# A change to a kernel

A Trainium2 kernel in Tile. Each change is traced through the code before it is run; then its result is given, and at the end why.

## The reference

~~~python
import jax, jax.numpy as jnp
from jax import lax
import numpy as np
D_MODEL = 1024
BATCH = 1
SEQ = 1024
DEPTH = 1
D_RNN = 1024
RNN_HEADS = 16
RNN_HEAD_DIM = D_RNN // RNN_HEADS
CONV_WIDTH = 4
RG_C = 8.0
D_SGU = 1024
SGU_GROUPS = 8
SGU_GROUP_DIM = D_SGU // SGU_GROUPS
CHUNK = 128
IN_COLS = 2 * D_RNN + 2 * D_SGU + 2 * D_MODEL
SPLIT_POINTS = (D_RNN, 2 * D_RNN, 2 * D_RNN + D_SGU, 2 * D_RNN + 2 * D_SGU, 2 * D_RNN + 2 * D_SGU + D_MODEL)
D_FF = -(-8 * D_MODEL // (3 * 256)) * 256
EPS = 1e-6
kernel_name = "hybrid_rglru_chunked_sgu_gated_block"
def rms_norm(x, g):
    xf = x.astype(jnp.float32)
    y = xf * lax.rsqrt(jnp.mean(xf * xf, axis=-1, keepdims=True) + EPS)
    return (y * g.astype(jnp.float32)).astype(x.dtype)
def layer_norm(x, g, b):
    xf = x.astype(jnp.float32)
    mu = jnp.mean(xf, axis=-1, keepdims=True)
    var = jnp.mean(jnp.square(xf - mu), axis=-1, keepdims=True)
    y = (xf - mu) * lax.rsqrt(var + EPS)
    return (y * g.astype(jnp.float32) + b.astype(jnp.float32)).astype(x.dtype)
def causal_depthwise_conv(x, w, b):
    s = x.shape[1]
    xp = jnp.pad(x, ((0, 0), (CONV_WIDTH - 1, 0), (0, 0)))
    y = b
    for k in range(CONV_WIDTH):
        y = y + xp[:, k:k + s, :] * w[k]
    return y
def rg_lru(x, w_a, b_a, w_x, b_x, lam):
    bsz, s, _ = x.shape
    xh = x.reshape(bsz, s, RNN_HEADS, RNN_HEAD_DIM)
    r = jax.nn.sigmoid(jnp.einsum('bshd,hde->bshe', xh, w_a) + b_a).reshape(bsz, s, D_RNN)
    i = jax.nn.sigmoid(jnp.einsum('bshd,hde->bshe', xh, w_x) + b_x).reshape(bsz, s, D_RNN)
    log_a = -RG_C * r.astype(jnp.float32) * jax.nn.softplus(-lam.astype(jnp.float32))
    a = jnp.exp(log_a)
    gated_x = jnp.sqrt(-jnp.expm1(2.0 * log_a)) * (i * x).astype(jnp.float32)
    def combine(c1, c2):
        a1, b1 = c1
        a2, b2 = c2
        return a1 * a2, a2 * b1 + b2
    _, h = lax.associative_scan(combine, (a, gated_x), axis=1)
    return h.astype(x.dtype)
def chunked_sgu(u, v, ln_g, ln_b, w_s, b_s):
    bsz, s, _ = v.shape
    n_chunks = s // CHUNK
    v = layer_norm(v, ln_g, ln_b)
    vc = v.reshape(bsz, n_chunks, CHUNK, SGU_GROUPS, SGU_GROUP_DIM)
    causal = jnp.tril(jnp.ones((CHUNK, CHUNK), dtype=bool))
    w = jnp.where(causal[None], w_s, jnp.zeros_like(w_s))
    mixed = jnp.einsum('gts,bnsgd->bntgd', w, vc) + b_s.T[None, None, :, :, None]
    return u * mixed.reshape(bsz, s, D_SGU)
def setup_inputs(seed: int = 0) -> dict:
    key = jax.random.key(seed)
    ks = jax.random.split(key, 24)
    f32 = jnp.float32
    def nrm(k, shape, scale):
        return jax.random.normal(k, shape, f32) * scale
    a_c = jax.random.uniform(ks[10], (DEPTH, D_RNN), f32, 0.9, 0.999)
    p = a_c ** (1.0 / RG_C)
    rg_lambda = jnp.log(p) - jnp.log1p(-p)
    return {
        "x": nrm(ks[0], (BATCH, SEQ, D_MODEL), 1.0),
        "norm_mix_g": 1.0 + nrm(ks[1], (DEPTH, D_MODEL), 0.02),
        "w_in": nrm(ks[2], (DEPTH, D_MODEL, IN_COLS), D_MODEL ** -0.5),
        "conv_w": nrm(ks[3], (DEPTH, CONV_WIDTH, D_RNN), CONV_WIDTH ** -0.5),
        "conv_b": nrm(ks[4], (DEPTH, D_RNN), 0.01),
        "rg_wa": nrm(ks[5], (DEPTH, RNN_HEADS, RNN_HEAD_DIM, RNN_HEAD_DIM), RNN_HEAD_DIM ** -0.5),
        "rg_ba": nrm(ks[6], (DEPTH, RNN_HEADS, RNN_HEAD_DIM), 0.01),
        "rg_wx": nrm(ks[7], (DEPTH, RNN_HEADS, RNN_HEAD_DIM, RNN_HEAD_DIM), RNN_HEAD_DIM ** -0.5),
        "rg_bx": nrm(ks[8], (DEPTH, RNN_HEADS, RNN_HEAD_DIM), 0.01),
        "rg_lambda": rg_lambda,
        "sgu_ln_g": 1.0 + nrm(ks[11], (DEPTH, D_SGU), 0.02),
        "sgu_ln_b": nrm(ks[12], (DEPTH, D_SGU), 0.01),
        "sgu_ws": nrm(ks[13], (DEPTH, SGU_GROUPS, CHUNK, CHUNK), CHUNK ** -0.5),
        "sgu_bs": 1.0 + nrm(ks[14], (DEPTH, SGU_GROUPS, CHUNK), 0.02),
        "w_proj_a": nrm(ks[15], (DEPTH, D_RNN, D_MODEL), D_RNN ** -0.5),
        "w_proj_b": nrm(ks[16], (DEPTH, D_SGU, D_MODEL), D_SGU ** -0.5),
        "w_out": nrm(ks[17], (DEPTH, D_MODEL, D_MODEL), D_MODEL ** -0.5),
        "norm_ffn_g": 1.0 + nrm(ks[18], (DEPTH, D_MODEL), 0.02),
        "w_gate_up": nrm(ks[19], (DEPTH, D_MODEL, 2 * D_FF), D_MODEL ** -0.5),
        "w_down": nrm(ks[20], (DEPTH, D_FF, D_MODEL), D_FF ** -0.5),
        "norm_final_g": 1.0 + nrm(ks[21], (D_MODEL,), 0.02),
    }
def reference(x, norm_mix_g, w_in, conv_w, conv_b, rg_wa, rg_ba, rg_wx, rg_bx, rg_lambda,
              sgu_ln_g, sgu_ln_b, sgu_ws, sgu_bs, w_proj_a, w_proj_b, w_out,
              norm_ffn_g, w_gate_up, w_down, norm_final_g):
    for l in range(DEPTH):
        h = rms_norm(x, norm_mix_g[l])
        proj = h @ w_in[l]
        rnn_x, rnn_gate, sgu_u, sgu_v, gate_a, gate_b = jnp.split(proj, SPLIT_POINTS, axis=-1)
        rnn_x = causal_depthwise_conv(rnn_x, conv_w[l], conv_b[l])
        y_a = jax.nn.gelu(rnn_gate) * rg_lru(rnn_x, rg_wa[l], rg_ba[l], rg_wx[l], rg_bx[l], rg_lambda[l])
        y_b = chunked_sgu(jax.nn.gelu(sgu_u), jax.nn.gelu(sgu_v), sgu_ln_g[l], sgu_ln_b[l], sgu_ws[l], sgu_bs[l])
        merged = jax.nn.sigmoid(gate_a) * (y_a @ w_proj_a[l]) + jax.nn.sigmoid(gate_b) * (y_b @ w_proj_b[l])
        x = x + merged @ w_out[l]
        h = rms_norm(x, norm_ffn_g[l])
        g, u = jnp.split(h @ w_gate_up[l], 2, axis=-1)
        x = x + (jax.nn.silu(g) * u) @ w_down[l]
    return rms_norm(x, norm_final_g)
_first_inputs = setup_inputs
def setup_inputs(seed=0):
    import zlib
    import numpy as np
    out = dict(_first_inputs(seed))
    spreads = {}
    factors = {'norm_mix_g': 4.09,
     'conv_b': 10.852,
     'rg_ba': 64.0,
     'rg_bx': 64.0,
     'sgu_ln_g': 37.916,
     'sgu_ln_b': 64.0,
     'sgu_bs': 26.892,
     'norm_ffn_g': 15.495,
     'norm_final_g': 7.528}
    for name, (base, spread) in spreads.items():
        noise = np.random.default_rng([zlib.crc32(name.encode()), seed]).standard_normal(out[name].shape)
        drawn = base * np.exp(spread * noise) if base else spread * noise
        out[name] = __import__('jax').numpy.asarray(drawn.astype(out[name].dtype))
    for name, factor in factors.items():
        out[name] = (out[name] * factor).astype(out[name].dtype)
    return out
_narrow_inputs = setup_inputs
def setup_inputs(seed=0):
    out = dict(_narrow_inputs(seed))
    wider = {'conv_b': 3.31,
     'rg_ba': 4.71,
     'rg_bx': 4.9,
     'sgu_ln_g': 3.5,
     'sgu_ln_b': 4.22,
     'sgu_bs': 3.38,
     'norm_final_g': 3.09}
    for name, times in wider.items():
        mean = out[name].mean()
        out[name] = (mean + times * (out[name] - mean)).astype(out[name].dtype)
    return out
_drawn_inputs = setup_inputs
def setup_inputs(seed=0):
    import zlib
    import numpy as np
    out = dict(_drawn_inputs(seed))
    spreads = {}
    factors = {}
    for name, (base, spread) in spreads.items():
        noise = np.random.default_rng([zlib.crc32(name.encode()), seed]).standard_normal(out[name].shape)
        drawn = base * np.exp(spread * noise) if base else spread * noise
        out[name] = __import__('jax').numpy.asarray(drawn.astype(out[name].dtype))
    for name, factor in factors.items():
        out[name] = (out[name] * factor).astype(out[name].dtype)
    return out
~~~

## The kernel

This version passes the check below.

~~~python
from contextlib import ExitStack
import concourse.bass as bass
import concourse.tile as tile
from concourse import mybir
from concourse.masks import make_identity
from concourse._compat import with_exitstack
F32 = mybir.dt.float32
F32R = mybir.dt.float32r
AF = mybir.ActivationFunctionType
ALU = mybir.AluOpType
P = 128
T = 1024
D = 1024
NT = T // P
NK = D // P
HALF = 512
CONV = 4
GROUPS = 8
DFF = 2816
NF = DFF // P
CHUNKS = [(0, 2)] + [(k, 4) for k in range(2, NF, 4)]
NCH = len(CHUNKS)
EPS = 1e-6
RG_C = 8.0
PV = {}
_o = 0
for _name, _n in (("conv_w", 32), ("conv_b", 8), ("ba", 8), ("bx", 8), ("lam", 8), ("ln_g", 8), ("ln_b", 8)):
    PV[_name] = (_o, _o + _n)
    _o += _n
NPV = _o
RNN_X, RNN_GATE, SGU_U, SGU_V, GATE_A, GATE_B = 0, 8, 16, 24, 32, 40
def hs(h):
    return slice(h * HALF, (h + 1) * HALF)
def ts(t):
    return slice(t * P, (t + 1) * P)
@with_exitstack
def block_kernel(ctx: ExitStack, tc: tile.TileContext, a: dict, out: bass.AP):
    nc = tc.nc
    act, dve, pool, pe = nc.scalar, nc.vector, nc.gpsimd, nc.tensor
    const = ctx.enter_context(tc.tile_pool(name="const", bufs=1))
    slots = ctx.enter_context(tc.tile_pool(name="slots", bufs=7))
    wpool = ctx.enter_context(tc.tile_pool(name="wpool", bufs=2))
    psum = ctx.enter_context(tc.tile_pool(name="psum", bufs=8, space=bass.MemoryType.PSUM))
    dram = ctx.enter_context(tc.tile_pool(name="dram", bufs=1, space=bass.MemoryType.DRAM))
    small = ctx.enter_context(tc.tile_pool(name="small", bufs=4))
    def blocks(name):
        return [[dram.tile([P, 4, HALF], F32, name=f"{name}{h}{kh}") for kh in range(2)] for h in range(2)]
    ya_d, yb_d, mb_d = blocks("ya_d"), blocks("yb_d"), blocks("mb_d")
    sga_d = [dram.tile([P, T], F32, name=f"sga_d{f}") for f in range(NK)]
    sgb_d = [dram.tile([P, T], F32, name=f"sgb_d{f}") for f in range(NK)]
    mix_d = [dram.tile([P, GROUPS // 2, T], F32, name=f"mix_d{q}") for q in range(2)]
    ff_d = [dram.tile([P, nk, T], F32, name=f"ff_d{c}") for c, (_, nk) in enumerate(CHUNKS)]
    def ps(name):
        return psum.tile([P, HALF], F32, name=name, tag="ps")
    def slot(name, shape=(P, 4, 2, HALF), dt=F32R):
        return slots.tile(list(shape), dt, name=name, tag="s")
    def split(hi, lo, src, eng=None):
        act.activation(hi, src, AF.Copy)
        (eng or dve).tensor_sub(lo, src, hi.bitcast(F32))
    def mm3(o, lh, ll, rh, rl, start, stop, **kw):
        pe.matmul(o, lh, rh, start=start, stop=False, **kw)
        pe.matmul(o, lh, rl, start=False, stop=False, **kw)
        pe.matmul(o, ll, rh, start=False, stop=stop, **kw)
    clock = [0]
    due = {}
    def later(n, fn):
        due.setdefault(clock[0] + n, []).append(fn)
    def tick():
        clock[0] += 1
        for fn in due.pop(clock[0], []):
            fn()
    loads, queue, where, left, ready = [], [], {}, [], {}
    state = {"load": 0, "next": 0, "limit": 0}
    def enqueue(ld, key, make):
        where[key] = len(queue)
        left[ld] += 1
        queue.append((ld, key, make))
    def new_load(src, nk=4):
        loads.append([src, nk, None])
        left.append(0)
        return len(loads) - 1
    def start_loads():
        while state["load"] < len(loads) and (state["load"] < 2 or left[state["load"] - 2] == 0):
            ld = loads[state["load"]]
            ld[2] = wpool.tile([P, 4, HALF], F32, name=f"wraw{state['load']}", tag="wraw")
            nc.sync.dma_start(ld[2][:, :ld[1]], ld[0])
            state["load"] += 1
    def pump(upto):
        while state["next"] < min(upto, len(queue)):
            start_loads()
            ld, key, make = queue[state["next"]]
            ready[key] = make(loads[ld][2])
            left[ld] -= 1
            state["next"] += 1
        start_loads()
    def weight(key):
        i = where[key]
        pump(i + 1)
        pump(min(i + 1 + AHEAD, state["limit"]))
        return ready[key]
    def allow(n):
        state["limit"] = n
        pump(min(n, state["next"] + 1))
    def split_w(src, name):
        hl = wpool.tile([P, 2, HALF], F32R, name=name, tag="whl", bufs=8)
        split(hl[:, 0], hl[:, 1], src)
        return hl
    def plan_tm(name, src, nk, raws):
        for j in range(raws):
            ld = new_load(src[j], nk)
            for k in range(nk):
                key = (name, j * nk + k)
                enqueue(ld, key, lambda raw, k=k, key=key: split_w(raw[:, k], f"{key[0]}_{key[1]}"))
    LEFT = {"M1": "A11", "M2": "A12", "M3": "S4", "M4": "A22", "M5": "S1", "M6": "S2", "M7": "S3"}
    STEADY = ("M1", "M6", "M2", "M7", "M5", "M4", "M3")
    FIRST = ("M1", "M6", "M5", "M2", "M7", "M4", "M3")
    NORMED = ("M1", "M2", "M6", "M5", "M7", "M4", "M3")
    cur, postponed = {"misc": None}, []
    def plan(names, srcs, order=STEADY):
        lds = [new_load(s) for s in srcs]
        for m in order:
            for name, ld in zip(names, lds):
                def make(raw, name=name, m=m):
                    b11, b21, b12, b22 = (raw[:, i] for i in range(4))
                    if m == "M1":
                        return split_w(b11, f"{name}_b11")
                    if m == "M2":
                        return split_w(b21, f"{name}_b21")
                    if m == "M6":
                        dve.tensor_sub(b11, b12, b11)
                        dve.tensor_sub(b12, b22, b12)
                        ready[(name, "b22")] = split_w(b22, f"{name}_b22")
                        dve.tensor_sub(b22, b22, b11)
                        return split_w(b22, f"{name}_t2")
                    if m == "M7":
                        return split_w(b12, f"{name}_t3")
                    if m == "M5":
                        return split_w(b11, f"{name}_t1")
                    if m == "M4":
                        dve.tensor_sub(b21, b21, b22)
                        return split_w(b21, f"{name}_t4")
                    return ready[(name, "b22")]
                enqueue(ld, (name, m), make)
    def wino(name, ops, c11, c21, c12, c22, c21_dst=None, order=STEADY):
        t, done = {}, set()
        def u(n):
            t[n] = cur["misc"].tile([P, HALF], F32, name=f"{name}_{n}", tag="u", bufs=6)
            return t[n]
        def post(m):
            done.add(m)
            if m == "M1":
                act.activation(u("y1"), t["p1"], AF.Copy)
            elif m == "M2":
                c11(t["p1"])
            elif m == "M6":
                dve.tensor_add(u("u2"), t["y1"], t["p2"])
            elif m == "M7":
                dve.tensor_add(u("u3"), t["y1"], t["p2"])
            elif m == "M4":
                d = t["y1"] if c21_dst is None else c21_dst
                dve.tensor_add(d, t["y1"], t["p2"])
                c21(d)
            elif m == "M3":
                dve.tensor_add(t["u2"], t["u2"], t["p3"])
                c12(t["u2"])
            if m in ("M5", "M7") and {"M5", "M7"} <= done:
                dve.tensor_add(t["u3"], t["u3"], t["p3"])
                c22(t["u3"])
        for m in order:
            w = weight((name, m))
            x = ops[LEFT[m]]
            p = {"M1": "p1", "M2": "p1", "M6": "p2", "M7": "p2", "M4": "p2", "M5": "p3", "M3": "p3"}[m]
            start, stop = m in ("M1", "M6", "M5"), m in ("M2", "M4", "M3")
            if start:
                t[p] = ps(f"{name}_{p}")
            for k in range(4):
                mm3(t[p], w[:, 0, ts(k)], w[:, 1, ts(k)], x[:, k, 0], x[:, k, 1], start and k == 0,
                    stop and k == 3, skip_group_check=True)
            if cur["misc"] is None:
                postponed.append(lambda m=m: post(m))
            else:
                post(m)
            yield
    def run(*gens, hooks=()):
        gens, i = list(gens), 0
        while gens:
            for g in list(gens):
                try:
                    next(g)
                except StopIteration:
                    gens.remove(g)
                    continue
                tick()
                if i < len(hooks) and hooks[i] is not None:
                    hooks[i]()
                i += 1
    def operands(st, name):
        ops = {}
        (a11, a12), (a21, a22) = st
        def put(key, src, ks):
            if key not in ops:
                ops[key] = slot(f"{name}_{key}")
            for k in ks:
                split(ops[key][:, k, 0], ops[key][:, k, 1], src[:, k])
        def s2(ks):
            if "S2" not in ops:
                ops["S2"] = slot(f"{name}_S2")
            for k in ks:
                pool.tensor_sub(a11[:, k], a11[:, k], a21[:, k])
                s = cur["misc"].tile([P, HALF], F32, name=f"{name}_s2{k}", tag="u", bufs=6)
                pool.tensor_sub(s, a22[:, k], a11[:, k])
                split(ops["S2"][:, k, 0], ops["S2"][:, k, 1], s)
                pool.tensor_add(a21[:, k], a21[:, k], a22[:, k])
        def s4(ks):
            for k in ks:
                pool.tensor_sub(a12[:, k], a12[:, k], a22[:, k])
                pool.tensor_add(a12[:, k], a12[:, k], a11[:, k])
        lo, hi = (0, 1), (2, 3)
        def piece(fn, *x):
            return lambda: fn(*x)
        def both(*fns):
            return lambda: [fn() for fn in fns]
        res = [piece(put, "A11", a11, lo + hi), piece(s2, lo), piece(s2, hi)]
        for key, src in (("S1", a21), ("A12", a12), ("S3", a11), ("A22", a22), ("S4", a12)):
            for ks in (lo, hi):
                f = piece(put, key, src, ks)
                res.append(both(f, piece(s4, ks)) if key == "A22" else f)
        return ops, res
    AHEAD = 5
    for hf in range(2):
        plan_tm(f"wv{hf}", a["w_v"][2 * hf:2 * hf + 2], 4, 2)
    plan(["u0", "u1"], [a["w_u"][0], a["w_u"][1]], FIRST)
    IN = ["r0", "u2", "r1", "u3", "r2", "g0", "r3", "g1", "r4", "g2", "r5", "g3", "r6", "g4", "r7", "g5", "g6", "g7"]
    for n in IN:
        plan([n], [a[f"w_{n[0]}"][int(n[1])]])
    for n in "ba":
        plan([f"p{n}0", f"p{n}1"], [a[f"w_p{n}"][0], a[f"w_p{n}"][1]], FIRST)
        for q in (2, 3):
            plan([f"p{n}{q}"], [a[f"w_p{n}"][q]])
    for hf in range(2):
        plan_tm(f"wo{hf}", a["w_out"][2 * hf:2 * hf + 2], 4, 2)
    plan(["f0", "f1"], [a["w_gu"][0], a["w_gu"][1]], NORMED)
    for f in range(2, NF):
        plan([f"f{f}"], [a["w_gu"][f]])
    for c, (k, nk) in enumerate(CHUNKS):
        for hf in range(2):
            plan_tm(f"wd{c}{hf}", [a["w_down"][hf][:, k:k + nk]], nk, 1)
    pv = const.tile([P, NPV], F32, name="pv")
    eps_t = const.tile([P, 1], F32, name="eps_t")
    ident = const.tile([P, P], F32, name="ident")
    dve.memset(eps_t, EPS)
    make_identity(nc, ident)
    act.activation(small.tile([P, 1], F32, name="warm"), eps_t, AF.Sqrt)
    def par(name, f):
        o = PV[name][0] + f
        return pv[:, o:o + 1]
    def rstd_of(var, scale, name):
        s = small.tile([P, 4], F32, name=name, tag="rstd")
        dve.tensor_scalar(s[:, 0:1], var, scale, EPS, ALU.mult, ALU.add)
        act.activation(s[:, 1:2], var, AF.Sqrt, scale=scale, bias=eps_t)
        dve.reciprocal(s[:, 1:2], s[:, 1:2])
        dve.scalar_tensor_tensor(s[:, 2:3], s[:, 0:1], s[:, 1:2], s[:, 1:2], ALU.mult, ALU.mult)
        dve.tensor_scalar(s[:, 2:3], s[:, 2:3], -0.5, 1.5, ALU.mult, ALU.add)
        dve.tensor_mul(s[:, 3:4], s[:, 2:3], s[:, 1:2])
        return s[:, 3:4]
    def normed(dst, src, gain, name, halves=1):
        n = D // halves
        ssq = small.tile([P, 2], F32, name=f"{name}_ssq", tag="ssq")
        cols = [slice(i * n, (i + 1) * n) for i in range(halves)]
        for i, c in enumerate(cols):
            act.activation(dst[:, c], src[:, c], AF.Square, accum_out=ssq[:, i:i + 1])
        if halves == 2:
            dve.tensor_add(ssq[:, 0:1], ssq[:, 0:1], ssq[:, 1:2])
        r = rstd_of(ssq[:, 0:1], 1.0 / D, name)
        for c in cols:
            dve.scalar_tensor_tensor(dst[:, c], src[:, c], r, gain[:, c], ALU.mult, ALU.mult)
            yield c
    def transposed(src, name):
        res = []
        for q in range(2):
            tp = ps(f"{name}_t{q}")
            for j in range(4):
                pe.transpose(tp[:, ts(j)], src[:, ts(4 * q + j)], ident)
            res.append(tp.rearrange("p (j t) -> p j t", j=4))
        return res
    def tm_half(acc, name, A, t, ks, free=False):
        for k in ks:
            w = weight((name, k))
            x = A[t // 4][k // 4][:, k % 4, :, ts(t % 4)]
            mm3(acc, x[:, 0], x[:, 1], w[:, 0], w[:, 1], k == 0, k == NK - 1)
            if free:
                allow(state["limit"] + 1)
    state["limit"] = NK
    H = [[slot(f"h{h}{kh}") for kh in range(2)] for h in range(2)]
    tmp = slot("tmp", (P, 4, D), F32)
    with tc.tile_pool(name="phv", bufs=1) as wk:
        g_mix, hn = tmp[:, 3], tmp[:, 2]
        ws = wk.tile([P, GROUPS, 2, P], F32R, name="ws")
        shift = wk.tile([P, GROUPS, P], F32, name="shift")
        ones = wk.tile([P, P], F32R, name="ones")
        wraw = wk.tile([P, GROUPS, P], F32, name="ws_raw", tag="vn", bufs=2)
        bs_bc = wk.tile([P, GROUPS, P], F32, name="bs_bc", tag="vn", bufs=2)
        v0 = {}
        def x_norm(t):
            xt = tmp[:, t % 2]
            for c in ((slice(0, HALF), slice(HALF, D)) if t == 0 else (slice(0, D),)):
                nc.sync.dma_start(xt[:, c], a["x"][ts(t), c])
            if t == 0:
                nc.sync.dma_start(g_mix, a["norm_mix_g"].to_broadcast([P, D]))
                start_loads()
            if t == 1:
                nc.scalar.dma_start(pv, a["pv"])
                nc.scalar.dma_start(wraw, a["ws"])
                nc.scalar.dma_start(bs_bc, a["sgu_bs"].rearrange("a (g t) -> a g t", g=GROUPS)
                                    .to_broadcast([P, GROUPS, P]))
            for _ in normed(hn, xt, g_mix, f"rx{t}", 2 if t == 0 else 1):
                pass
        def x_fm(t):
            for kh, tp in enumerate(transposed(hn, f"hx{t}")):
                d = H[t // 4][kh][:, :, :, ts(t % 4)]
                split(d[:, :, 0], d[:, :, 1], tp)
        def gelu_v0(t, acc):
            v0[t] = wk.tile([P, HALF], F32, name=f"va{t}")
            act.activation(v0[t], acc, AF.Gelu_apprx_tanh)
        def ws_split():
            pool.affine_select(wraw, wraw, pattern=[[0, GROUPS], [1, P]], compare_op=ALU.is_ge, fill=0.0,
                               base=0, channel_multiplier=-1)
            act.activation(ones, ident, AF.Copy, scale=0.0, bias=1.0)
            split(ws[:, :, 0], ws[:, :, 1], wraw)
        def ws_sums():
            for q in range(2):
                rs = ps(f"rs{q}")
                pe.matmul(rs, ones, ws[:, 4 * q:4 * q + 4, 0], start=True, stop=False)
                pe.matmul(rs, ones, ws[:, 4 * q:4 * q + 4, 1], start=False, stop=True)
                for j in range(4):
                    g = 4 * q + j
                    dve.scalar_tensor_tensor(shift[:, g], rs[:, ts(j)], par("ln_b", g), bs_bc[:, g],
                                             ALU.mult, ALU.add)
        x_norm(0)
        x_fm(0)
        x_norm(1)
        prev = None
        for t in range(NT):
            acc = ps(f"pv0{t}")
            tm_half(acc, "wv0", H, t, range(NK), free=t == NT - 1)
            if t + 1 < NT:
                x_fm(t + 1)
            if t % 2:
                gelu_v0(t - 1, prev)
                gelu_v0(t, acc)
            if t + 2 < NT:
                x_norm(t + 2)
            if t == 2:
                ws_split()
            if t == 4:
                ws_sums()
            prev = acc
            tick()
        ops = {"A11": H[0][0], "A12": H[0][1], "A22": H[1][1], "S3": H[1][0]}
        ops["S1"], ops["S2"] = slot("h_S1"), slot("h_S2")
        def combine(eng, s, s2, x, y, sign, k):
            f = eng.tensor_add if sign > 0 else eng.tensor_sub
            f(s, x[:, k, 0].bitcast(F32), y[:, k, 0].bitcast(F32))
            f(s2, x[:, k, 1].bitcast(F32), y[:, k, 1].bitcast(F32))
            eng.tensor_add(s, s, s2)
        def s1_s2(i):
            k, s, s2 = i // 2, tmp[:, 2, :HALF], tmp[:, 2, HALF:]
            if i % 2 == 0:
                combine(pool, s, s2, H[1][0], H[1][1], 1, k)
                split(ops["S1"][:, k, 0], ops["S1"][:, k, 1], s)
            else:
                pool.tensor_sub(s, s, H[0][0][:, k, 0].bitcast(F32))
                pool.tensor_sub(s, s, H[0][0][:, k, 1].bitcast(F32))
                split(ops["S2"][:, k, 0], ops["S2"][:, k, 1], s)
        v1, stats, vn = {}, {}, {}
        def v_stats(t, acc):
            v1[t] = wk.tile([P, HALF], F32, name=f"vb{t}", tag="vb", bufs=2)
            act.activation(v1[t], acc, AF.Gelu_apprx_tanh)
            st = small.tile([P, 2, 6], F32, name=f"st{t}", tag="bnst")
            dve.bn_stats(st[:, 0], v0[t])
            dve.bn_stats(st[:, 1], v1[t])
            mv = small.tile([P, 2], F32, name=f"mv{t}", tag="bnmv")
            dve.bn_aggr(mv, st)
            stats[t] = mv
        def v_norm(t):
            mv = stats[t]
            r = rstd_of(mv[:, 1:2], 1.0, f"rv{t}")
            for src in (v0[t], v1[t]):
                dve.tensor_scalar(src, src, mv[:, 0:1], r, ALU.subtract, ALU.mult)
        def v_split(t):
            vn[t] = []
            for q, src in enumerate((v0[t], v1[t])):
                x = wk.tile([P, 2, HALF], F32R, name=f"vn{t}{q}", tag="vn", bufs=2)
                split(x[:, 0], x[:, 1], src)
                vn[t].append(x)
        def v_mix(t):
            for q, x in enumerate(vn[t]):
                mx = ps(f"mx{t}{q}")
                mt = wk.tile([P, 4, P], F32, name=f"mt{t}{q}", tag="mt", bufs=2)
                for j in range(4):
                    g = 4 * q + j
                    mm3(mx[:, ts(j)], x[:, 0, ts(j)], x[:, 1, ts(j)], ws[:, g, 0], ws[:, g, 1], True, True)
                for j in range(4):
                    act.activation(mt[:, j], mx[:, ts(j)], AF.Identity, scale=par("ln_g", 4 * q + j))
                pool.tensor_add(mt, mt, shift[:, 4 * q:4 * q + 4])
                nc.sync.dma_start(mix_d[q][:, :, ts(t)], mt)
        for t in range(NT):
            acc = ps(f"pv1{t}")
            if t == 0:
                state["limit"] = 2 * NK
            tm_half(acc, "wv1", H, t, range(NK), free=t == NT - 1)
            if t % 2:
                if t > 1:
                    v_mix(t - 2)
                v_stats(t - 1, prev)
                v_stats(t, acc)
                v_norm(t - 1)
                v_norm(t)
                v_split(t - 1)
            elif t:
                v_mix(t - 2)
                v_split(t - 1)
            s1_s2(t)
            prev = acc
            tick()
        state["limit"] = where[("wo0", NK - 1)] + 1
        res = {}
        def call(n, i):
            return lambda c: res[n][i](c)
        U = {n: wino(n, ops, *(call(n, i) for i in range(4)), order=FIRST) for n in ("u0", "u1")}
        def head(n):
            next(U[n])
            tick()
        head("u0")
        head("u1")
        v_mix(6)
        v_split(7)
        head("u0")
        head("u1")
        v_mix(7)
        head("u0")
        head("u1")
    def new_misc(name):
        cur["pool"] = tc.tile_pool(name=name, bufs=1, side="right")
        cur["misc"] = cur["pool"].__enter__()
    def end_misc():
        cur["pool"].__exit__(None, None, None)
        cur["misc"] = None
    def u_tile(name, tag="u"):
        return cur["misc"].tile([P, HALF], F32, name=name, tag=tag, bufs=6 if tag == "u" else 1)
    def load(dst, src):
        nc.sync.dma_start(dst, src)
    def store(dst, src):
        nc.sync.dma_start(dst, src)
    new_misc("misc1")
    with tc.tile_pool(name="phr", bufs=2) as wk:
        def u_out(q, h, j):
            g = 2 * q + j
            def fn(c):
                if q < 2:
                    m = wk.tile([P, HALF], F32, name=f"mix{g}{h}", tag=("th", "xc")[q])
                else:
                    m = u_tile(f"mix{g}{h}")
                load(m, mix_d[g // 4][:, g % 4, hs(h)])
                act.activation(c, c, AF.Gelu_apprx_tanh)
                y = m if h + j == 0 else c
                dve.tensor_mul(y, m, c)
                store(yb_d[h][g // 4][:, g % 4], y)
            return fn
        def u_outs(q):
            return [u_out(q, *x) for x in ((0, 0), (1, 0), (0, 1), (1, 1))]
        for q in range(2):
            res[f"u{q}"] = u_outs(q)
        for fn in postponed:
            fn()
        postponed.clear()
        ops["S4"] = slot("h_S4")
        def s3_s4(i):
            key, x, y = (("S3", ops["A11"], H[1][0]), ("S4", ops["A12"], ops["S2"]))[i // 4]
            k = i % 4
            s, s2 = (wk.tile([P, HALF], F32, name=f"{key}{n}{k}", tag=n) for n in ("gt0", "gt1"))
            combine(dve if i < 4 else pool, s, s2, x, y, -1, k)
            split(ops[key][:, k, 0], ops[key][:, k, 1], s)
        for i in range(4):
            s3_s4(i)
        run(U["u0"], U["u1"], hooks=[lambda: s3_s4(4), lambda: s3_s4(5), lambda: s3_s4(6), lambda: s3_s4(7)])
        lam = pv[:, slice(*PV["lam"])]
        sp = {n: small.tile([P, 8], F32, name=f"sp_{n}", bufs=1) for n in ("e", "z", "z2", "p", "m", "c4", "c8")}
        act.activation(sp["e"], lam, AF.Abs)
        act.activation(sp["e"], sp["e"], AF.Exp, scale=-1.0)
        dve.tensor_scalar(sp["z"], sp["e"], 2.0, None, ALU.add)
        dve.reciprocal(sp["z"], sp["z"])
        dve.tensor_mul(sp["z"], sp["z"], sp["e"])
        dve.tensor_mul(sp["z2"], sp["z"], sp["z"])
        dve.tensor_scalar(sp["p"], sp["z2"], 1.0 / 17, None, ALU.mult)
        for c in (15, 13, 11, 9, 7, 5, 3):
            dve.scalar_tensor_tensor(sp["p"], sp["p"], 1.0 / c, sp["z2"], ALU.add, ALU.mult)
        dve.scalar_tensor_tensor(sp["p"], sp["p"], 1.0, sp["z"], ALU.add, ALU.mult)
        dve.tensor_scalar(sp["m"], lam, -1.0, 0.0, ALU.mult, ALU.max)
        dve.scalar_tensor_tensor(sp["p"], sp["p"], 2.0, sp["m"], ALU.mult, ALU.add)
        dve.tensor_scalar(sp["c4"], sp["p"], RG_C / 2, None, ALU.mult)
        dve.tensor_scalar(sp["c8"], sp["p"], -RG_C, None, ALU.mult)
        def gate_pair(f):
            kept = []
            def out_(h, d, last=False):
                def fn(c):
                    kept.append((c, d[f][:, hs(h)], h == 0 and d is sga_d))
                    if last:
                        for c, to, in_psum in kept:
                            y = u_tile(f"sg{f}") if in_psum else c
                            act.activation(y, c, AF.Sigmoid)
                            store(to, y)
                return fn
            return wino(f"g{f}", ops, out_(0, sga_d), out_(1, sga_d), out_(0, sgb_d, True), out_(1, sgb_d))
        def rnn_pair(f):
            graw = wk.tile([P, 2, P], F32, name=f"graw{f}", tag="graw", bufs=1)
            load(graw, a["rg_w"][f])
            wg = wk.tile([P, 2, 2, P], F32R, name=f"wg{f}", tag="wg", bufs=1)
            split(wg[:, 0], wg[:, 1], graw)
            xr = wk.tile([P, CONV - 1 + T], F32, name=f"xr{f}", tag="xr", bufs=1)
            pool.memset(xr[:, :CONV - 1], 0.0)
            xc, xs, acc, r, i, q = {}, {}, {}, {}, {}, {}
            gg = wk.tile([P, 2, HALF], F32, name=f"gg{f}", tag="gg", bufs=1)
            pre = {}
            def conv(h, c):
                if h == 0:
                    act.activation(xr[:, CONV - 1:CONV - 1 + HALF], c, AF.Copy)
                o = xc[h] = wk.tile([P, HALF], F32, name=f"xc{f}{h}", tag="xc")
                act.activation(o, c, AF.Identity, scale=par("conv_w", CONV * f + CONV - 1), bias=par("conv_b", f))
                for k in range(CONV - 1):
                    dve.scalar_tensor_tensor(o, xr[:, h * HALF + k:h * HALF + k + HALF],
                                             par("conv_w", CONV * f + k), o, ALU.mult, ALU.add)
                later(1, lambda: parts(h))
                later(4, lambda: gates(h))
            def parts(h):
                xs[h] = wk.tile([P, 2, HALF], F32R, name=f"xs{f}{h}", tag="xs", bufs=1)
                split(xs[h][:, 0], xs[h][:, 1], xc[h])
            def gates(h):
                for n in range(2):
                    acc[h, n] = ps(f"pgt{f}{h}{n}")
                    mm3(acc[h, n], wg[:, 0, n], wg[:, 1, n], xs[h][:, 0], xs[h][:, 1], True, True)
                if h == 1:
                    later(1, sigmoids)
            def sigmoids():
                for h in range(2):
                    for n, d in enumerate((r, i)):
                        d[h] = wk.tile([P, HALF], F32, name=f"gt{f}{h}{n}", tag=f"gt{n}")
                        act.activation(d[h], acc[h, n], AF.Sigmoid, bias=par("bx" if n else "ba", f))
                later(1, decays)
            def decays():
                for h in range(2):
                    q[h] = wk.tile([P, HALF], F32, name=f"th{f}{h}", tag="th")
                    act.activation(q[h], r[h], AF.Tanh, scale=sp["c4"][:, f:f + 1])
                    act.activation(r[h], r[h], AF.Exp, scale=sp["c8"][:, f:f + 1])
                    pool.tensor_mul(i[h], i[h], xc[h])
                later(1, factors)
            def factors():
                for h in range(2):
                    dve.scalar_tensor_tensor(q[h], r[h], 1.0, q[h], ALU.add, ALU.mult)
                    dve.scalar_tensor_tensor(r[h], q[h], 2.0, q[h], ALU.subtract, ALU.mult)
                    pool.tensor_scalar(q[h], q[h], -1.0, 1.0, ALU.mult, ALU.add)
                later(1, roots)
            def roots():
                for h in range(2):
                    act.activation(r[h], r[h], AF.Sqrt, scale=-1.0)
                later(1, scan)
            def scan():
                for h in range(2):
                    dve.tensor_mul(i[h], i[h], r[h])
                    dve.tensor_tensor_scan(xc[h], q[h], i[h], xc[0][:, HALF - 1:] if h else 0.0, ALU.mult, ALU.add)
                    dve.tensor_mul(gg[:, h], gg[:, h], xc[h])
                    store(ya_d[h][f // 4][:, f % 4], gg[:, h])
            def gate(h):
                def fn(c):
                    pre[h] = c
                    if len(pre) == 2:
                        for k in range(2):
                            act.activation(gg[:, k], pre[k], AF.Gelu_apprx_tanh)
                return fn
            return wino(f"r{f}", ops, lambda c: conv(0, c), lambda c: conv(1, c), gate(0), gate(1),
                        c21_dst=xr[:, CONV - 1 + HALF:])
        for n in IN[:IN.index("g5") + 1]:
            k = int(n[1])
            run({"r": rnn_pair, "g": gate_pair, "u": lambda q: wino(f"u{q}", ops, *u_outs(q))}[n[0]](k))
    stg = ctx.enter_context(tc.tile_pool(name="stg", bufs=4))
    def staged(src, name):
        st = [[None, None], [None, None]]
        for kh in range(2):
            for h in range(2):
                st[h][kh] = stg.tile([P, 4, HALF], F32, name=f"{name}{h}{kh}", tag="stg")
                load(st[h][kh], src[h][kh])
        return st
    st = staged(yb_d, "st_b")
    run(gate_pair(6))
    opsb, pieces = operands(st, "yb")
    run(gate_pair(7), hooks=pieces[:7])
    def proj(which, q, ops, d, post, order=STEADY):
        def out_(h, j):
            def fn(c):
                f = 2 * q + j
                g = u_tile(f"s{which}{f}{h}", "sg" if q < 2 else "u")
                load(g, d[f][:, hs(h)])
                dve.tensor_mul(g, g, c)
                post(h, f, g)
            return fn
        return wino(f"p{which}{q}", ops, out_(0, 0), out_(1, 0), out_(0, 1), out_(1, 1), order=order)
    def to_mb(h, f, g):
        store(mb_d[h][f // 4][:, f % 4], g)
    run(proj("b", 0, opsb, sgb_d, to_mb, FIRST), proj("b", 1, opsb, sgb_d, to_mb, FIRST),
        hooks=pieces[7:])
    st = staged(ya_d, "st_a")
    opsa, pieces = operands(st, "ya")
    run(proj("b", 2, opsb, sgb_d, to_mb))
    run(proj("b", 3, opsb, sgb_d, to_mb), hooks=pieces[:7])
    mrg = []
    def to_merged(h, f, g):
        if not mrg:
            mrg.extend(staged(mb_d, "mrg"))
        m = mrg[h][f // 4][:, f % 4]
        dve.tensor_add(m, m, g)
    run(proj("a", 0, opsa, sga_d, to_merged, FIRST), proj("a", 1, opsa, sga_d, to_merged, FIRST),
        hooks=pieces[7:])
    run(proj("a", 2, opsa, sga_d, to_merged))
    A = [[None, None], [None, None]]
    def merged_part(h, kh, ks):
        if A[h][kh] is None:
            A[h][kh] = slot(f"m{h}{kh}")
        for k in ks:
            split(A[h][kh][:, k, 0], A[h][kh][:, k, 1], mrg[h][kh][:, k])
    run(proj("a", 3, opsa, sga_d, to_merged),
        hooks=[lambda: merged_part(0, 0, range(4)), lambda: merged_part(1, 0, range(4)),
               lambda: merged_part(0, 1, (0, 1)), lambda: merged_part(1, 1, (0, 1)),
               lambda: (merged_part(0, 1, (2,)), merged_part(1, 1, (3,))), lambda: merged_part(1, 1, (2,)),
               lambda: merged_part(0, 1, (3,))])
    end_misc()
    X2 = []
    for i in range(4):
        b = stg.tile([P, 2, D], F32, name=f"x2_{i}", tag="stg")
        load(b, a["x"][2 * i * P:(2 * i + 2) * P, :].rearrange("(j p) d -> p j d", p=P))
        X2 += [b[:, 0], b[:, 1]]
    order = [0, 4, 1, 5, 2, 6, 3, 7]
    for i in range(0, NT, 4):
        acc = {t: ps(f"po0{t}") for t in order[i:i + 4]}
        for ks in (range(4), range(4, 8)):
            for t in acc:
                tm_half(acc[t], "wo0", A, t, ks, free=t == order[-1])
                tick()
        for t in acc:
            dve.tensor_add(X2[t][:, hs(0)], X2[t][:, hs(0)], acc[t])
    opsf = {"A11": A[0][0], "A12": A[0][1], "A22": A[1][1], "S3": A[1][0]}
    for n in ("S1", "S2", "S4"):
        opsf[n] = slot(f"f_{n}")
    state["limit"] = where[("wo1", NK - 1)] + 1
    with tc.tile_pool(name="pho", bufs=1, side="right") as wk:
        gain = wk.tile([P, D], F32, name="g_ffn")
        load(gain, a["norm_ffn_g"].to_broadcast([P, D]))
        held = {}
        def temp(n, t):
            return wk.tile([P, 4, P], F32, name=f"{n}_{t}", tag="t", bufs=3)
        def norm2(t):
            hn = held["hn"] = wk.tile([P, D], F32, name=f"hf{t}", tag="hn")
            for _ in normed(hn, X2[t], gain, f"rf{t}"):
                pass
        def fm2(t):
            x1, x2 = transposed(held["hn"], f"h2{t}")
            c = ts(t % 4)
            def put(key, src, eng=None):
                split(opsf[key][:, :, 0, c], opsf[key][:, :, 1, c], src, eng)
            if t < 4:
                put("A11", x1)
                put("A12", x2)
                held["pair"] = (x1, x2)
                return
            a11, a12 = held["pair"]
            t21 = temp("t21", t)
            act.activation(t21, x1, AF.Copy)
            t3 = temp("t3", t)
            dve.tensor_sub(t3, a11, t21)
            dve.tensor_add(t21, t21, x2)
            t2 = temp("t2", t)
            dve.tensor_sub(t2, t21, a11)
            put("S2", t2, pool)
            put("S1", t21, pool)
            dve.tensor_sub(t2, a12, t2)
            put("S3", t3, pool)
            put("A22", x2)
            put("S4", t2, pool)
        pend = None
        for n, t in enumerate(order):
            acc = ps(f"po1{t}")
            tm_half(acc, "wo1", A, t, range(NK), free=n == NT - 1)
            if pend is not None:
                fm2(pend)
            dve.tensor_add(X2[t][:, hs(1)], X2[t][:, hs(1)], acc)
            norm2(t)
            pend = t
            tick()
        state["limit"] = len(queue)
        res.clear()
        U = {n: wino(n, opsf, *(call(n, i) for i in range(4)), order=NORMED) for n in ("f0", "f1")}
        head("f0")
        head("f1")
        fm2(pend)
    new_misc("misc2")
    def ff_outs(f):
        sl, up = {}, {}
        def done(h):
            if h in up and h in sl:
                dve.tensor_mul(up[h], up[h], sl[h])
                c = (f + 2) // 4
                store(ff_d[c][:, f - CHUNKS[c][0], hs(h)], up[h])
        def gate(h):
            def fn(c):
                act.activation(c, c, AF.Silu)
                sl[h] = c
                done(h)
            return fn
        def upf(h):
            def fn(c):
                up[h] = c
                done(h)
            return fn
        return gate(0), gate(1), upf(0), upf(1)
    for f in range(2):
        res[f"f{f}"] = ff_outs(f)
    for fn in postponed:
        fn()
    postponed.clear()
    run(U["f0"], U["f1"])
    for f in range(2, NF - 1):
        run(wino(f"f{f}", opsf, *ff_outs(f)))
    ffp = {}
    def ff_load(c):
        nk = CHUNKS[c][1]
        raw = slot(f"fraw{c}", (P, 4, T), F32)
        load(raw[:, :nk], ff_d[c])
        ffp[c] = (raw, {}, nk)
    def ff_split(c, i):
        raw, y, nk = ffp[c]
        h, k = divmod(i, nk)
        if h > 1:
            return
        if k == 0:
            y[h] = slot(f"fhl{c}{h}")
        split(y[h][:, k, 0], y[h][:, k, 1], raw[:, k, hs(h)])
    run(wino(f"f{NF - 1}", opsf, *ff_outs(NF - 1)),
        hooks=[lambda: ff_load(0), None, None] + [lambda i=i: ff_split(0, i) for i in range(4)])
    end_misc()
    g_fin = None
    for c in range(NCH):
        nk = ffp[c][2]
        last = c == NCH - 1
        y = ffp[c][1]
        if not last:
            ff_load(c + 1)
        else:
            g_fin = slot("g_fin", (P, 4, D), F32)
            load(g_fin[:, 0], a["norm_final_g"].to_broadcast([P, D]))
        order = [(t, hf) for hf in range(2) for t in range(NT)]
        if last:
            order = [(t, hf) for t in range(NT) for hf in range(2)]
        for n, (t, hf) in enumerate(order):
            acc = ps(f"pd{c}{t}{hf}")
            for k in range(nk):
                x, w = y[t // 4][:, k, :, ts(t % 4)], weight((f"wd{c}{hf}", k))
                mm3(acc, x[:, 0], x[:, 1], w[:, 0], w[:, 1], k == 0, k == nk - 1)
            dve.tensor_add(X2[t][:, hs(hf)], X2[t][:, hs(hf)], acc)
            tick()
            if not last and n >= 4:
                ff_split(c + 1, n - 4)
            if last:
                o = g_fin[:, 1 + t % 3]
                if hf == 0:
                    ssq = small.tile([P, 2], F32, name=f"ro{t}_ssq", tag="ssq")
                act.activation(o[:, hs(hf)], X2[t][:, hs(hf)], AF.Square, accum_out=ssq[:, hf:hf + 1])
                if hf == 1:
                    dve.tensor_add(ssq[:, 0:1], ssq[:, 0:1], ssq[:, 1:2])
                    r = rstd_of(ssq[:, 0:1], 1.0 / D, f"ro{t}")
                    for cs in ((hs(0), hs(1)) if t == NT - 1 else (slice(0, D),)):
                        dve.scalar_tensor_tensor(o[:, cs], X2[t][:, cs], r, g_fin[:, 0, cs], ALU.mult, ALU.mult)
                        nc.sync.dma_start(out[ts(t), cs], o[:, cs])
def _layout(inputs):
    import numpy as np
    f = {k: np.ascontiguousarray(np.asarray(v)) for k, v in inputs.items()}
    def pairs(w, first, second):
        b = w.reshape(2, 4, P, -1, P).transpose(3, 2, 0, 1, 4)
        return np.stack([b[first], b[second]], axis=2).reshape(len(first), P, 4, HALF)
    def tm(w):
        return w.reshape(2, 4, P, 2, HALF).transpose(3, 0, 2, 1, 4).reshape(4, P, 4, HALF)
    def ch(v):
        return v.reshape(-1, P).T
    w_in = f["w_in"][0]
    n8, even = np.arange(NK), np.arange(0, NK, 2)
    ff = np.arange(NF)
    arrays = {
        "x": f["x"][0],
        "w_r": pairs(w_in, RNN_X + n8, RNN_GATE + n8),
        "w_u": pairs(w_in, SGU_U + even, SGU_U + 1 + even),
        "w_g": pairs(w_in, GATE_A + n8, GATE_B + n8),
        "w_v": tm(w_in[:, SGU_V * P:(SGU_V + 8) * P]),
        "w_pa": pairs(f["w_proj_a"][0], even, even + 1),
        "w_pb": pairs(f["w_proj_b"][0], even, even + 1),
        "w_out": tm(f["w_out"][0]),
        "w_gu": pairs(f["w_gate_up"][0], ff, NF + ff),
        "w_down": f["w_down"][0].reshape(NF, P, 2, HALF).transpose(2, 1, 0, 3),
        "norm_mix_g": f["norm_mix_g"][:1],
        "norm_ffn_g": f["norm_ffn_g"][:1],
        "norm_final_g": f["norm_final_g"][None],
        "sgu_bs": f["sgu_bs"].reshape(1, -1),
        "ws": f["sgu_ws"][0].transpose(2, 0, 1),
    }
    conv = f["conv_w"][0].reshape(CONV, NK, P).transpose(2, 1, 0).reshape(P, CONV * NK)
    arrays["pv"] = np.concatenate(
        [conv] + [ch(f[n][0].reshape(-1)) for n in ("conv_b", "rg_ba", "rg_bx", "rg_lambda", "sgu_ln_g", "sgu_ln_b")],
        axis=1)
    rg = np.zeros((NK, 2, 64, 2, 2, 64), np.float32)
    for n, name in enumerate(("rg_wa", "rg_wx")):
        w = f[name][0].reshape(NK, 2, 64, 64)
        for h in range(2):
            rg[:, h, :, n, h, :] = w[:, h]
    arrays["rg_w"] = rg.reshape(NK, P, 2, P)
    return {k: np.ascontiguousarray(v) for k, v in arrays.items()}
def kernel(**inputs):
    import numpy as _np
    import concourse.bacc as _bacc
    import concourse.tile as _tile
    from concourse import mybir as _mybir
    from concourse.bass_utils import run_bass_kernel_spmd as _run
    nc = _bacc.Bacc("TRN2", target_bir_lowering=False, num_devices=1)
    arrays, aps = {}, {}
    for name, v in _layout(inputs).items():
        arrays[f"in_{name}_dram"] = v
        aps[name] = nc.dram_tensor(f"in_{name}_dram", v.shape, _mybir.dt.from_np(v.dtype), kind="ExternalInput").ap()
    o = nc.dram_tensor("out_dram", (T, D), _mybir.dt.from_np(_np.dtype("float32")), kind="ExternalOutput").ap()
    with _tile.TileContext(nc) as tc:
        block_kernel(tc, aps, o)
    r = _run(nc, [arrays], core_ids=[0])
    return r.results[0]["out_dram"].reshape(1, T, D)
~~~

## The check

Each version is built for the chip and then run in the instruction-level simulator with its race detector on. The run must end, and the outputs must be finite and agree with the reference within bounds. A version can fail by a data race, a semaphore race, a deadlock, NaN or inf, wrong values, a read of memory that it has not written, or a refusal by the build. The simulator fills memory that was never written with NaN and refuses most reads of bytes that still belong to an earlier tile. Tile gives a tile its slot at its first write; tiles of one tag take their slots in the order in which the code first writes them, while other ready work may be reordered; a deadlock over slots is found when the kernel is built.

## Change 1, to the kernel above

~~~diff
--- before.py
+++ after.py
@@ -113,7 +113,7 @@
                 enqueue(ld, key, lambda raw, k=k, key=key: split_w(raw[:, k], f"{key[0]}_{key[1]}"))
     LEFT = {"M1": "A11", "M2": "A12", "M3": "S4", "M4": "A22", "M5": "S1", "M6": "S2", "M7": "S3"}
     STEADY = ("M1", "M6", "M2", "M7", "M5", "M4", "M3")
-    FIRST = ("M1", "M6", "M5", "M2", "M7", "M4", "M3")
+    FIRST = ("M1", "M5", "M6", "M2", "M7", "M4", "M3")
     NORMED = ("M1", "M2", "M6", "M5", "M7", "M4", "M3")
     cur, postponed = {"misc": None}, []
     def plan(names, srcs, order=STEADY):
@@ -202,29 +202,24 @@
                 ops[key] = slot(f"{name}_{key}")
             for k in ks:
                 split(ops[key][:, k, 0], ops[key][:, k, 1], src[:, k])
-        def s2(ks):
-            if "S2" not in ops:
-                ops["S2"] = slot(f"{name}_S2")
-            for k in ks:
-                pool.tensor_sub(a11[:, k], a11[:, k], a21[:, k])
-                s = cur["misc"].tile([P, HALF], F32, name=f"{name}_s2{k}", tag="u", bufs=6)
-                pool.tensor_sub(s, a22[:, k], a11[:, k])
-                split(ops["S2"][:, k, 0], ops["S2"][:, k, 1], s)
-                pool.tensor_add(a21[:, k], a21[:, k], a22[:, k])
-        def s4(ks):
-            for k in ks:
-                pool.tensor_sub(a12[:, k], a12[:, k], a22[:, k])
-                pool.tensor_add(a12[:, k], a12[:, k], a11[:, k])
+        def each(eng, fn, o, x, y):
+            for k in range(4):
+                getattr(eng, fn)(o[:, k], x[:, k], y[:, k])
         lo, hi = (0, 1), (2, 3)
-        def piece(fn, *x):
-            return lambda: fn(*x)
-        def both(*fns):
-            return lambda: [fn() for fn in fns]
-        res = [piece(put, "A11", a11, lo + hi), piece(s2, lo), piece(s2, hi)]
-        for key, src in (("S1", a21), ("A12", a12), ("S3", a11), ("A22", a22), ("S4", a12)):
-            for ks in (lo, hi):
-                f = piece(put, key, src, ks)
-                res.append(both(f, piece(s4, ks)) if key == "A22" else f)
+        res = [lambda: (put("A11", a11, lo + hi), each(pool, "tensor_sub", a11, a11, a21)),
+               lambda: (put("A22", a22, lo + hi), each(pool, "tensor_add", a21, a21, a22)),
+               None,
+               lambda: put("A12", a12, lo),
+               lambda: put("A12", a12, hi),
+               lambda: put("S1", a21, lo),
+               lambda: (put("S1", a21, hi), each(dve, "tensor_sub", a22, a22, a11)),
+               lambda: (put("S2", a22, lo), each(pool, "tensor_sub", a12, a12, a22)),
+               lambda: put("S2", a22, hi),
+               lambda: put("S3", a11, lo),
+               lambda: put("S3", a11, hi),
+               None,
+               lambda: put("S4", a12, lo),
+               lambda: put("S4", a12, hi)]
         return ops, res
     AHEAD = 5
     for hf in range(2):
~~~

### Trace

1. The diff, in order.
- `FIRST` becomes M1, M5, M6, M2, M7, M4, M3. It drives `plan` and `wino` for u0/u1, pb0/pb1 and pa0/pa1, and so touches tags `whl`, `wraw`, `ps` and `u`.
- `s2`, `s4`, `piece` and `both` go. With them go the `u`-tag temporaries of S2.
- `each` is new: four [P,512] elementwise ops per call, in place on `stg` tiles.
- `res` goes from 13 entries to 14. It sets the order in which seven `s`-tag tiles are first written and when the `stg` tiles are last read.

2. Operand algebra. Hook 0 puts A11, then makes a11 = a11-a21 (S3). Hook 1 puts A22, then a21 = a21+a22 (S1). Hook 6 makes a22 = a22-S3, which is S2. Hook 7 makes a12 = a12-S2, which is S4; the old `a12 - a22 + a11` gave the same. A12 is put at 3 and 4, before 7 overwrites it. A22 is put at 1, before 6 overwrites it. All values are right, and every op is fp32 in SBUF on DVE or Pool, with equal shapes and start partition 0.

3. Are the operands there when used? `pieces[:7]` run inside a seven-step generator, which leaves A11, A22, A12 and S1 complete. The two-generator run under the new `FIRST` yields M1 at 0,1; M5 at 2,3; M6 at 4,5; M2 at 6,7; M7 at 8,9; M4 at 10,11; M3 at 12,13. S2 is put by hooks 0 and 1 (used from step 4), S3 by 2 and 3 (used at 8), S4 by 5 and 6 (used at 12). `x = ops[LEFT[m]]` always finds its key, filled.

4. Slots of tag `s`, 7 bufs. First writes under g7 (steady order M1, M6, M2, M7, M5, M4, M3): A11 follows the old A11's last use at step 0; A22 follows the old S2's at step 1; A12 at hook 3 has four released and needs three; S1 at hook 5 has six released and needs four. S2, S3 and S4 follow the end of g7. b3 followed by a0/a1 runs the same way. No cycle.

5. `stg`, 4 bufs: does mrg collide with st_a? `pieces[7:]` now has seven entries, so S4 hi is hook 6, which runs after pa0's M2 step. Inside that step `post("M2")` calls c11, then `to_merged`, then `staged(mb_d, "mrg")`. Formerly the tail had six entries and finished at hook 5. So the load of the fourth mrg tile is written before the last reader of a12.
a11 and a21 are no longer read after hook 3 and a22 after hook 1, so three slots come free. The fourth waits for S4 hi: `split(...)` by ACT and DVE from a12.
Those instructions need only the Pool subtraction from hook 0 and the `S4` slot opened at hook 5. They need nothing from the mrg load, and other ready work may be scheduled past a first write that has no slot. The `tensor_add` in this step touches mrg[0][0], which has its slot. The printed facts show no dependency cycle, though the scheduler's own lines are absent, so a build deadlock keeps a modest chance.

6. Tag `u`, 6 bufs: two generators hold y1, u2, u3 each, six in all. The former S2 temporaries are gone, so demand falls.

7. PSUM under the new order. u0 and u1 open p1, p3, p2: six banks, as before, plus two mx tiles at v_mix(7) for eight. M5 has `start` true with its own `ps` tile, so its flag clears only its own bank. M7 continues p2 after M6, M2 continues p1, and M3 continues p3 after M5. The Trainium skill on PSUM allows a synchronised read mid-group, which y1 and u2 rely on. `post("M5")` before M6 does nothing, because M7 is not in `done`; at M7, u3 is y1+p2+p3, as wanted.

8. Tag `whl`, 8 bufs. At the first weight, queue indices 0 to 5 are made: M1, M1, M5, M5, then M6 twice with two tiles each, eight tiles. At index 2: M5x2, four from M6, M2x2, eight. At index 4: four from M6, M2x2, M7x2, eight. It fits.

9. What do those tiles hold? `plan` enqueues `for m in order`, and `pump` calls `make` in queue order. `M6` contains
`dve.tensor_sub(b11, b12, b11)` and `dve.tensor_sub(b12, b22, b12)`,
while `M5` is only `return split_w(b11, f"{name}_t1")`. The name t1 means B12-B11, and only M6's make forms it. STEADY and NORMED put M6 ahead of M5; the old `FIRST` did too.

10. Does anything else form T1 first? M1's make is `split_w(b11, ...)`, which leaves the raw bytes alone. `pump` makes M1(u0), M1(u1), M5(u0), M5(u1), then M6(u0). So M5's tile holds raw B11. Tile orders the split before the later in-place subtraction by program order, so the wrong value is deterministic. It is no race, and every byte read was loaded by DMA.

11. Does the error cancel? M5 becomes S1·B11 where S1·(B12-B11) is needed. It enters p3, and through it `c22(t["u3"])` and, after M3 joins p3, `c12(t["u2"])`. The error is S1·(2·B11-B12), of the size of the product itself. c11 and c21 are untouched. For u0/u1 this spoils feature blocks 1 and 3 of sgu_u; for pb0/pb1 and pa0/pa1 it spoils blocks 1 and 3 of both projections, both sequence halves.

12. Does it turn into NaN? Gelu, products and later norms see finite values of ordinary size, and RMS plus EPS stays positive. `w_out` mixes the spoiled blocks into every output channel, so no tolerance for fp32-like work hides it.

13. Weighing. The new operand schedule holds; its riskiest place is mrg's fourth tile ahead of S4 hi, which has no printed cycle. The certain fault is that M5's weight is split before M6 turns b11 into T1, on every schedule. The forecast is a run that ends with finite but wrong values, with a build deadlock over `stg` as the lesser possibility.

Verdict before the run: it gives wrong values (chance of passing: 2 in 100).

### Result

The version gave wrong values.

~~~text
output 0 (1, 1024, 1024): relative error 1.187e+00 (under 2e-2 is asked for); farthest at (0, 659, 404): -15.972744941711426 for 32.64723205566406
~~~

## Trying a fix

Step 9 found this fault. The relative error 1.187e+00, with -15.97 for 32.65 at (0, 659, 404), fits raw B11 in `M5`'s tile. Whichever of `M5` and `M6` is made first must form `T1`; this keeps the new `FIRST`.

~~~diff
--- before.py
+++ after.py
@@ -127,6 +127,7 @@
                     if m == "M2":
                         return split_w(b21, f"{name}_b21")
+                    if m == min("M5", "M6", key=order.index):
+                        dve.tensor_sub(b11, b12, b11)
                     if m == "M6":
-                        dve.tensor_sub(b11, b12, b11)
                         dve.tensor_sub(b12, b22, b12)
                         ready[(name, "b22")] = split_w(b22, f"{name}_b22")
~~~

Under `FIRST`, `M5` now forms B12-B11 after M1's split and before `M6` overwrites b12; `M6` reuses it for T2. Under `STEADY` and `NORMED`, `M6` still forms it, once. No tile is added, so the `whl` demand is unchanged, and the failing run already completed with these slots and hooks. The remaining risk is a second wrong value hidden in the new operand pieces, whose algebra was recounted and holds. Chance of passing: 95 in 100.

The patched version passed the check.

The run confirms that forming `T1` at the earlier of `M5` and `M6` gives values within the bounds, with the new `FIRST` and the new operand pieces both kept; the patched version was not run on a chip. The patch cures the fault, adds no ordering beyond the data's own, and gives up no part of the change. `STEADY` and `NORMED` issue the same subtractions as before. The code shows no other place to mend.

## Why change 1 failed

A weight split from a tile that is changed in place has to be made after the step that forms its value and before any step that overwrites that value. `plan` enqueues in `for m in order`, so the list that orders the products also orders those steps. The rule comes from the kernel's code. Before the change all three orders put M6 before M5, which protected the plain split in M5. A chip would be harmed too, because the emitted instructions compute the wrong product whatever the timing.

The trace in hindsight. Steps 9 to 11 decided it: the build order, the raw B11 in M5's tile, and the error term in `p3`. The weight tile counts in step 8, eight at queue indices 0, 2 and 4, recount correctly for pb0/pb1 and pa0/pa1, as do the hook positions in steps 3 and 5. For u0/u1 the count at the first weight is false: the eight `allow` calls in the last `wv1` tile have already made queue indices 0 to 7, which is ten tiles, so the two M2 tiles wait for the M1 tiles to be released. The old `FIRST` made ten there too.

Step 7 is false in "six banks, as before, plus two mx tiles at v_mix(7) for eight". At `v_mix(7)` u0 and u1 have run M1 and M5 only, so four accumulators are open; six are open only after the next two `head` calls.

Step 11 leaves out one path: the wrong sgu_u blocks also enter every block of projection b through `y_b`.

Steps 5 and 13 left a build deadlock over `stg` open without the scheduler's lines. The failing version was built and ran to its end, so that doubt is settled. The patched version keeps the same operand schedule.

To carry over. When a list that orders the products also orders how their weights are built, check for each moved entry which other branches write its source in place and which sources its own branch writes. A branch that forms a value has to run before the entries that use it, and a branch that overwrites a value has to run after them, unless it saves the split of that value first, as `M6` does with b22 for `M3`.
